# A change to a kernel

A Trainium2 kernel in raw Bass. Each change is traced through the code before it is run; then its result is given, and at the end why.

## The inputs

From the reference program:

~~~python
D_MODEL = 1024
BATCH = 1
SEQ = 512
DEPTH = 1
N_BRANCH = 4
MIX = D_MODEL // 4
ML_HEADS = 4
ML_DH = MIX // ML_HEADS
ML_CHUNK = 64
GLA_HEADS = 4
GLA_DH = MIX // GLA_HEADS
GLA_RANK = 16
GLA_TAU = 16.0
GLA_CHUNK = 16
CONF_WIDTH = 31
SC_WIDTH = 3
FFN_WIDTH = 3
FFN_HIDDEN = ((8 * D_MODEL // 3 + 255) // 256) * 256
EPS = 1e-6
IN_SPLITS = (
    ("ml_q", MIX), ("ml_k", MIX), ("ml_v", MIX), ("ml_o", MIX),
    ("ml_i", ML_HEADS), ("ml_f", ML_HEADS),
    ("gla_q", MIX), ("gla_k", MIX), ("gla_v", MIX), ("gla_r", MIX), ("gla_a", GLA_RANK),
    ("conf", 2 * MIX),
    ("sc", 3 * MIX),
    ("gate", N_BRANCH * D_MODEL),
)
IN_WIDTH = sum(w for _, w in IN_SPLITS)
POOL_WIDTH = D_MODEL // 2
POOL_GROUPS = 4
POOL_GROUP_DIM = POOL_WIDTH // POOL_GROUPS
POOL_WINDOWS = (2, 4, 8, 16)
N_HEADS = 8
HEAD_DIM = 64
ATTN_WIDTH = N_HEADS * HEAD_DIM
ROT_DIM = HEAD_DIM // 4
ROPE_THETA = 500000.0
IDX_HEADS = 8
IDX_DIM = 64
TOPK_MAX = 256
Q_BLOCK = 128
def setup_inputs(seed=0):
    out = dict(first_inputs(seed))
    for name, value in second_inputs(seed + 1).items():
        if name != "x":
            out[name + "_2"] = value
    return out
def setup_inputs(seed=0):
    import zlib
    import numpy as np
    out = dict(_drawn_inputs(seed))
    spreads = {}
    factors = {'tm_post_g': 3.066,
     'cm_post_g': 3.112,
     'ml_i_bias': 64.0,
     'ml_norm_g': 7.443,
     'gla_a_bias': 6.866,
     'gla_norm_g': 6.089,
     'conf_dw_b': 8.0,
     'conf_ln_g': 6.412,
     'conf_ln_b': 34.152,
     'conf_out_b': 25.09,
     'merge_gate_b': 8.0,
     'conv_b_2': 4.422,
     'norm_mix_g_2': 2.955,
     'norm_ffn_g_2': 3.384}
    for name, (base, spread) in spreads.items():
        noise = np.random.default_rng([zlib.crc32(name.encode()), seed]).standard_normal(out[name].shape)
        drawn = base * np.exp(spread * noise) if base else spread * noise
        out[name] = __import__('jax').numpy.asarray(drawn.astype(out[name].dtype))
    for name, factor in factors.items():
        out[name] = (out[name] * factor).astype(out[name].dtype)
    return out
~~~

## The kernel

This version passes the check below. Parts that the changes do not touch are left out, as marked.

~~~python
import numpy as np
import concourse.bass as bass
from concourse import mybir
from contextlib import ExitStack
FP32 = mybir.dt.float32
F32R = mybir.dt.float32r
U32 = mybir.dt.uint32
ALU = mybir.AluOpType
ACT = mybir.ActivationFunctionType
AX = mybir.AxisListType
P = 128
D = 1024
S = 512
# ... lines 14 to 38 left out
VECTORS = [
    [("c", 8), ("ada_b", 48), ("tm_pre_g", 8), ("tm_post_g", 8), ("cm_pre_g", 8), ("cm_post_g", 8), ("conf_out_b", 8)],
# ... lines 41 to 116 left out
GATE_OF = {"y3": "gate3", "y2": "gate2", "y0": "gate0", "y1": "gate1", "yp": "gp", "ya": "ga"}
ORDER = {0: tuple(range(8)), 1: tuple(range(8)), 2: (7, 0, 1, 2, 3, 4, 5, 6), 3: tuple(range(8))}
def program(nc, A, out):
    ctx = ExitStack()
    with ctx:
# ... lines 122 to 124 left out
        def sem(name):
            if name not in sems:
                sems[name] = ctx.enter_context(nc.semaphore(name))
            return sems[name]
# ... lines 129 to 135 left out
        y_lo = sb("y_lo", [P, 4, S], F32R)
# ... lines 137 to 147 left out
        work = sb("work", [P, WORK])
# ... lines 149 to 154 left out
                v = v.rearrange("p (a b) -> p a b", a=shape[0])
            if len(shape) == 3:
                v = v.rearrange("p (a b c) -> p a b c", a=shape[0], b=shape[1])
            return v
        def const(name):
            at, n = CONST_AT[name]
            return cst[:, at:at + n]
        def col(name, i=0, n=1):
            at = COLUMN[name]
            return par[:, at + i:at + i + n]
        ident = const("ident")
        x_tok, rows_in = area(0, TT, D), area(4096, len(VECTORS), P)
        ada_first = [area(4864 + UNIT * k, KT, 2 * P) for k in range(6)]
        gates, merged = area(0, KT, S), area(KT * S, KT, S)
        sc_z, sc_c, sc_acc = area(0, MT, 2 + S), area(1040, MT, S), area(2080, MT, S)
        cf_u, cf_s, cf_acc = area(4096, MT, 30 + S), area(5184, MT, S), area(6208, MT, S)
        R = 2 * KT * S
        ada_later = [area(R + UNIT * k, KT, 2 * P) for k in range(4)]
        def ada_place(n):
            return ada_first[n % 6] if n < 8 else ada_later[(n + 2) % 4]
        def ada_load(eng, n):
            eng.dma_start(ada_place(n), A["ada_w"][0][:, n * 2 * P:(n + 1) * 2 * P].rearrange("(k p) n -> p k n", p=P))\
               .then_inc(sem(f"ada_in{n % 8}"), 16)
        ADA_BY_PE = (2, 5)
        def summed(n):
            return n + 1 - sum(m < n for m in ADA_BY_PE)
        def vector_load(eng, g):
            r = 0
            for name, n in VECTORS[g]:
                base, _, tap = name.partition("/")
                a = A[base]
                if tap:
                    src = a[0, int(tap), :].rearrange("(t p) -> t p", p=P)
                elif len(a.shape) == 3:
                    src = a[0].rearrange("k (t p) -> (k t) p", p=P)
                else:
# ... lines 191 to 200 stand in the diff
        ml_rows = area(R + 4128, 6, S)
        ml_masked = sq
        gl_q, gl_k, gl_r, gl_v = area(R, MT, S), area(R + 1024, MT, S), area(R + 2048, MT, S), area(R + 3072, TT, MIX)
        gl_bs, gl_e, gl_kd = area(R + 4096, MT, S), area(R + 5120, 2, S), area(R + 6144, MT, S)
        gl_u, gl_ab = area(R + 4096, HD, NC), area(R + 6144, HD, NC)
        gl_sq, gl_at, gl_o = area(R + 8192, S), area(R + 8704, TT, P), area(R + 9216, S)
        gl_a = small[:, 128:128 + MT * NC]
        gl_kdt = sq
        hid, cbuf, ybuf = area(0, FT, S), area(FT * S, 2, 2, S), area(FT * S + 4 * S, KT, S)
        pool_t, pooled = area(0, 2, 16 + S), area(1584, POOL_G, 16 + S)
        iq, ik = area(4096, 4, S), area(6144, S)
        turned, turn_part = {"iq": area(6656, S), "ik": area(7168, S), "q": area(6656, S), "k": area(7168, S)}, area(7680, S)
        at_q, at_k, at_v = area(R, 4, S), area(R + 2048, 4, S), area(R + 4096, TT, S)
        masks = [area(R + 6144 + P * (qt * (qt + 1) // 2), (qt + 1) * P) for qt in range(TT)]
        at_s, at_pt, pool_w = area(R + 7424, 2, S), area(R + 8448, 2, S), area(R + 7424, POOL_G, P)
        o_tok, gain_final = area(0, TT, D), area(FT * S + 8 * S, D)
        c_act, ml_gt, ml_mt, ml_d, ml_ms = small[:, 0:8], small[:, 48:64], small[:, 64:80], (small[:, 96:100], small[:, 32:36]), small[:, 100:116]
        one = small[:, 249:250]
        rstd_tok = small[:, 250:250 + TT]
        acc = tbuf[:, 0, :]
        squared = area(0, KT, S)
        scaled = area(FT * S + 4 * S, 2, 2, S)
        iw_t, at_m, at_sum = small[:, 16:48], small[:, 192:208], small[:, 208:224]
        fin_s, eps = small[:, 224:236], small[:, 255:256]
        loaded = [sem("w_loaded0"), sem("w_loaded1")]
        hi_done = sem("w_hi_done")
        parted = [sem("w_parted0"), sem("w_parted1")]
        w_used = sem("w_used")
        full = [sem(f"bank_full{b}") for b in range(8)]
        read = [sem(f"bank_read{b}") for b in range(8)]
        def wait_full(eng, t, i=0):
            s, n, step = t.full
            eng.wait_ge(s, n + i * step)
        def wait_read(eng, t, i=0):
            eng.wait_ge(read[t.bank], t.n + i)
        def wait_free(pe, t, i=0):
# ... lines 237 to 251 left out
        U, unit = {}, 0
        for name, n in [("sc", 3), ("conf", 2), ("ifa", 1), ("ml", 4), ("gate3", 4), ("y3", 1), ("gla", 4),
                        ("gate2", 4), ("y2", 1), ("gate0", 4), ("y0", 1), ("gate1", 4), ("y1", 1),
                        ("wo", 4), ("up1", FT), ("down1", FT // 2),
# ... lines 256 to 276 left out
        tiles, T = Tiles(), {}
# ... lines 278 to 314 left out
        take("y2", GEMM, 8)
        for b in (0, 1):
            take(f"gate{b}", GEMM, 8)
            take(f"y{b}", GEMM, 8)
            if b == 0:
                take("ada1", AUX)
        take("wo", GEMM, 8)
        take("ss1", HOLD)
        take("ss2", HOLD)
        take("up1", GEMM, 4, FT // 2)
# ... lines 325 to 353 left out
        for name, per, step in [(n, 2, 1) for n in ("sc", "conf", "ml", "gla", "gate0", "gate1", "gate2", "gate3", "wo", "pool", "q", "k",
                                                    "v", "iq", "gp", "ga", "wo2")] + \
                [("up1", 2, 2), ("up2", 2, 2), ("ifa", 1, 1), ("ikw", 1, 1), ("yp", 4, 1), ("ya", 4, 1)] + \
# ... lines 357 to 367 left out
        T["ada0"][0].full, T["ada1"][0].full = (sem("ada_turned"), 8, 0), (sem("ada_turned"), 24, 0)
# ... lines 369 to 371 left out
        def _(sp):
# ... lines 373 to 407 left out
            for n in range(8):
# ... lines 409 to 413 left out
                ada_load(sp, n)
# ... lines 415 to 426 left out
            row_unit(U["y2"], A["w_conf_out"][0], 0)
            column_units("gate0", w, C_GATE)
            row_unit(U["y0"], A["w_ml_out"][0], 0)
            column_units("gate1", w, C_GATE + D)
            row_unit(U["y1"], A["w_gla_out"][0], 0)
            column_units("wo", A["w_o"][0], 0)
# ... lines 433 to 478 left out
            ffn_units("2", A["w_up_2"][0], A["w_down_2"][0])
            for tt in range(TT):
                sp.wait_ge(sem("out_ready"), tt + 1)
                sp.dma_start(out[0, tt * P:(tt + 1) * P, :], o_tok[:, tt, :]).then_inc(sem("stored"), 16)
            sp.wait_ge(sem("stored"), 16 * TT)
        @block.gpsimd
        def _(pool):
            pool.dma_start(cst[:, :], A["consts"][:, 0:N_CONST]).then_inc(sem("consts_in"), 16)
            pool.dma_start(bias_if[:, 0:1], A["ml_i_bias"].rearrange("a h -> h a")).then_inc(sem("bias_in"), 16)
            pool.dma_start(bias_if[:, 1:2], A["ml_f_bias"].rearrange("a h -> h a")).then_inc(sem("bias_in"), 16)
            pool.dma_start(gl_low[:, S:S + MIX], A["gla_w_a2"][0]).then_inc(sem("bias_in"), 16)
            pool.memset(eps, EPS).then_inc(sem("eps_set"), 1)
            pool.memset(one, 1.0).then_inc(sem("eps_set"), 1)
            wait_full(pool, T["xT"][KT - 1])
            pool.memset(sc_z[:, :, 0:2], 0.0).then_inc(sem("pads"), 1)
            wait_full(pool, T["ada0"][0])
            pool.memset(cf_u[:, :, 0:30], 0.0).then_inc(sem("pads"), 1)
            def lo(u):
                pool.wait_ge(hi_done, u + 1)
                pool.tensor_tensor(w_lo[u % 2][:, :], raw[u % 2][:, :], w_hi[u % 2][:, :].bitcast(FP32), ALU.subtract)\
                    .then_inc(parted[u % 2], 1)
            for u in range(IFA + 1):
                lo(u)
            for u in range(U["y3"] + 1, U["gate2"] + 1):
                lo(u)
            for k in range(2):
                wait_read(pool, T["gla"][4 + k])
            for n in (2, 1):
                wait_read(pool, T["ml_qk"][MH * TT - n])
            for n in range(MT * TT):
                t, j = divmod(n, TT)
                if n:
                    wait_full(pool, T["gl_u"][n - 1])
                for hh in range(2):
                    h = 2 * t + hh
                    pool.tensor_tensor(tbuf[:, hh, :].rearrange("p (c d) -> p c d", c=CPT),
# ... lines 515 to 521 stand in the diff
                with pool.Fori(0, FT // 2) as i:
                    for k in range(2):
                        pool.wait_ge(sem("silu" + n), i * 2 + k + 1)
                        conv_done(k, 1, i)
                        pool.tensor_tensor(work[:, bass.ds(i * (2 * S) + k * S, S)], cbuf[:, k, 0, :], cbuf[:, k, 1, :],
                                           ALU.mult).then_inc(sem("hid" + n), 1)
            def conv1_done(k, part, i):
                wait_read(pool, T["up1"][2 * k + part], i)
            def conv2_done(k, part, i):
                pool.wait_ge(sem("conv2"), i * 4 + (2 * k + part + 1))
            hidden("1", conv1_done)
            pool.wait_ge(sem("ss4_sum"), 1)
            pool.dma_start(pool_w[:, :, :], A["pool_w_2"][0].rearrange("g c d -> c g d")).then_inc(sem("pool_w_in"), 16)
            pool.dma_start(cst[:, N_CONST - 2 * S:N_CONST], A["consts"][:, N_CONST:]).then_inc(sem("rope_in"), 16)
            pool.memset(pooled[:, :, 0:16], 0.0).then_inc(sem("pads"), 1)
            def scaled_gate(name, cc):
                wait_read(pool, T[name][cc])
                pool.tensor_tensor(gates[:, cc, :], gates[:, cc, :], rstd[:, :], ALU.mult).then_inc(sem(f"{name}_scaled"), 1)
            for u in (U["v"] + 1, U["gp"], U["gp"] + 1):
                lo(u)
            for name, after in (("gp", "yp"), ("ga", "ya")):
                for c in range(4):
                    if c or name == "ga":
                        lo(U[name] + c + 1)
                    for k in range(2):
                        scaled_gate(name, 2 * c + k)
                lo(U[after] + 1)
                lo(U[after] + 2)
            for u in range(U["wo2"] + 1, U["up2"] + 1):
                lo(u)
            pool.wait_ge(sem("x_ready"), 4 * KT)
            pool.dma_start(gain_final, A["norm_final_g_2"].partition_broadcast(P)).then_inc(sem("gain_in"), 16)
            hidden("2", conv2_done)
        @block.scalar
        def _(act):
            ch = Chain(act, "act_step")
# ... lines 558 to 577 left out
            def rsqrt(t):
                wait_full(act, t)
                ch.link(act.activation(rstd[:, :], bank[t.bank][:, :], ACT.Ln, bias=eps))
                act.activation(rstd[:, :], rstd[:, :], ACT.Exp, scale=-0.5).then_inc(read[t.bank], 1)
            hn = [0]
            def norm_hi(shift=None):
                for c in range(KT):
# ... lines 585 to 587 left out
                    act.activation(h_hi[:, c, :], tbuf[:, c % 2, :], ACT.Identity, bias=b).then_inc(sem("h_hi"), 1)
# ... lines 589 to 597 left out
            def gate_step(name, c, bias, u, used):
                split(u + 1)
                for k in range(2):
# ... lines 601 to 603 left out
                    out_of(T[name][cc], gates[:, cc, :], ACT.Sigmoid, **({} if bias is None else {"bias": col("merge_gate_b", bias + cc)}))
# ... lines 605 to 635 left out
            act.activation(ml_rows[0:MH, 0, :], bank[t.bank][0:MH, :], ACT.Identity, bias=bias_if[:, 0:1])
            ch.link(act.activation(ml_rows[0:MH, 1, :], bank[t.bank][32:32 + MH, :], ACT.Identity, bias=bias_if[:, 1:2]))
            ch.link(act.activation(ml_rows[0:MH, 2, :], ml_rows[0:MH, 1, :], ACT.Abs))
            ch.link(act.activation(ml_rows[0:MH, 2, :], ml_rows[0:MH, 2, :], ACT.Exp, scale=-1.0))
            release(act.activation(ml_rows[0:MH, 2, :], ml_rows[0:MH, 2, :], ACT.Ln, bias=1.0), t)
# ... lines 641 to 649 left out
            def raw_gate(name, cc, bias=None):
                out_of(T[name][cc], gates[:, cc, :], ACT.Identity, **({} if bias is None else {"bias": col("merge_gate_b", bias + cc)}))
# ... lines 652 to 657 left out
            def ml_decay(h, j, n):
# ... lines 659 to 662 left out
                ins = act.activation(tbuf[:, n % 2, 0:P], ml_masked[:, h % 2, j * P:(j + 1) * P], ACT.Exp, bias=g)
                if j < TT - 1:
                    ins = act.activation(tbuf[:, n % 2, P:S - j * P], bank[T["ml_d"][h].bank][:, (j + 1) * P:S], ACT.Exp, bias=g)
# ... lines 666 to 683 left out
            out_of(T["gate3"][KT - 1], gates[:, KT - 1, :], ACT.Sigmoid, bias=col("merge_gate_b", 4 * KT - 1))
            split(U["y3"] + 1)
            for c in range(2):
                act.wait_ge(sem("cf_scaled"), c + 1)
                ch.link(act.activation(cf_acc[:, c, :], cf_acc[:, c, :], ACT.Silu, bias=col("conf_ln_b", c)))
# ... lines 689 to 691 left out
            ch.link(act.activation(ml_ms, ml_ms, ACT.Ln, scale=1.0 / HD, bias=eps))
# ... lines 693 to 697 left out
            for c in range(MT):
                t = T["gl_z"][c]
                wait_full(act, t)
                ch.link(act.activation(gl_e[:, c, :], bank[t.bank][:, :], ACT.Abs, bias=col("gla_a_bias", c)))
                ch.link(act.activation(gl_e[:, c, :], gl_e[:, c, :], ACT.Exp, scale=-1.0))
                act.activation(gl_e[:, c, :], gl_e[:, c, :], ACT.Ln, bias=1.0).then_inc(sem("gl_ln"), 1)
# ... lines 704 to 706 left out
            act.wait_ge(sem("y_lo"), 6)
# ... lines 708 to 716 left out
                        out_of(T["gla"][2 + k], gl_k[:, k, :], ACT.Copy)
                    split(u + 3)
                    act.wait_ge(sem("gl_scaled"), c)
                act.activation(gl_e[:, 0, :], gl_bs[:, c, :], ACT.Exp, scale=TAU)
                act.activation(gl_e[:, 1, :], gl_bs[:, c, :], ACT.Exp, scale=-TAU)
                act.activation(gl_kd[:, c, :], gl_kd[:, c, :], ACT.Exp, scale=TAU)
                act.activation(gl_a[:, c * NC:(c + 1) * NC], gl_bs[:, c, GC - 1::GC], ACT.Exp, scale=TAU).then_inc(sem("gl_exp"), 1)
            split(u + 4)
            for c in range(2):
                out_of(T["gla"][6 + c], gl_r[:, c, :], ACT.Silu)
            def gate2(tiles):
                for cc in tiles:
                    if cc % 2 == 0:
                        split(U["gate2"] + cc // 2 + 1)
                    wait_read(act, T["y3"][cc])
                    raw_gate("gate2", cc, 2 * KT)
            def gla_squares(c):
                t = T["gl_o"][c]
                wait_full(act, t)
                if c:
                    act.wait_ge(sem("y_src"), 4 + c)
                    wait_full(act, T["gl_ms"][c - 1])
                act.activation(gl_o, bank[t.bank][:, :], ACT.Copy)
                release(act.activation(gl_sq, bank[t.bank][:, :], ACT.Square), t)
            gate2(range(5))
            log_and_exp()
            gla_squares(0)
            rsqrt(T["gl_ms"][0])
            gate2(range(5, KT))
            open_gates("gate2")
            log_and_exp()
            gla_squares(1)
            rsqrt(T["gl_ms"][1])
            split(U["y2"] + 1)
            act.wait_ge(w_used, U["y2"] + 1)
            for k in range(2):
# ... lines 753 to 763 stand in the diff
                    ada_more(b, c)
                split(U[f"y{b}"] + 1)
                ada_more(b, 4)
            def merged_hi(n):
                for c in range(KT):
                    act.wait_ge(sem("added"), KT * n + c + 1)
                    act.activation(h_hi[:, c, :], merged[:, c, :], ACT.Copy).then_inc(sem("h_hi"), 1)
            def summed_square(n, src):
                return act.activation(squared[:, n, :], src, ACT.Square)
            log_and_exp()
            merged_hi(2)
            for c in range(4):
                split(U["wo"] + c + 1)
                for n in (2 * c, 2 * c + 1):
                    t = T["wo"][n]
                    wait_full(act, t)
                    act.activation(ybuf[:, n, :], bank[t.bank][:, :], ACT.Copy)
                    summed_square(n, bank[t.bank][:, :]).then_inc(read[t.bank], 1)
            rsqrt(T["ss1"][0])
            squares(1)
            rsqrt(T["ss2"][0])
            norm_hi(3 * KT)
            def ffn(n, taps, bias):
                up, down = U["up" + n], U["down" + n]
                deferred = n == "2"
                def part_hi(d, i=0):
                    act.wait_ge(sem("hid" + n), 2 * d + 3 + i * 2)
                    if d >= 2:
                        act.wait_ge(w_used, down + d - 1 + i)
                    k = 2 * (d % 2)
                    act.activation(y_hi[:, k:k + 2, :].rearrange("p a b -> p (a b)"), work[:, bass.ds(i * (2 * S) + d * 2 * S, 2 * S)],
                                   ACT.Copy).then_inc(sem("down_hi" + n), 1)
                def up_units(i, last=False):
                    for k in range(2):
                        split(up + k + 1, i * 2, 2)
                        if last:
                            part_hi(k)
                        act.wait_ge(sem("hid" + n), i * 2 + 1)
                        for part in range(2):
# ... lines 803 to 811 left out
                            if bias:
                                kw["bias"] = par[:, bass.ds(i * 2 + (COLUMN[bias] + part * FT + k), 1)]
# ... lines 814 to 852 left out
            ch.link(act.activation(rstd_tok, bank[t.bank][:, 0:TT], ACT.Ln, bias=eps))
# ... lines 854 to 903 left out
            def at_exponentials(n):
                N = (n // NH2 + 1) * P
                act.wait_ge(sem("at_max"), n + 1)
                act.activation(at_s[:, n % 2, 0:N], at_s[:, n % 2, 0:N], ACT.Exp, bias=at_m[:, n % 16:n % 16 + 1],
# ... lines 908 to 969 left out
            ch.link(act.activation(r, r, ACT.Ln, scale=1.0 / D, bias=eps))
            act.activation(r, r, ACT.Exp, scale=-0.5).then_inc(sem("fin_rstd"), 1)
        @block.tensor
        def _(pe):
            def weights_ready(u, i=0):
                pe.wait_ge(parted[u % 2], u // 2 + 1 + i)
            def three(dst, u, at, n, hi, lo, first, last):
                s = u % 2
                pe.matmul(dst, w_hi[s][:, at:at + n], hi, start=first, stop=False)
                pe.matmul(dst, w_hi[s][:, at:at + n], lo, start=False, stop=False)
                return pe.matmul(dst, w_lo[s][:, at:at + n], hi, start=False, stop=last)
            def three_v(dst, u, at, n, hi, lo, first, last):
                s = u % 2
                pe.matmul(dst, hi, w_hi[s][:, at:at + n], start=first, stop=False)
                pe.matmul(dst, lo, w_hi[s][:, at:at + n], start=False, stop=False)
                return pe.matmul(dst, hi, w_lo[s][:, at:at + n], start=False, stop=last)
            def ada_columns(t, n, first):
                if n == first:
                    wait_free(pe, t)
                alone = n in ADA_BY_PE
                if alone:
                    pe.wait_ge(sem(f"ada_in{n}"), 16)
                    pe.wait_ge(sem("c_act"), 1)
                else:
                    pe.wait_ge(sem("ada_summed"), summed(n))
                for k in range(2):
                    at = 2 * (n - first) + k
                    for r in range(KT if alone else 1):
                        mm = pe.matmul(bank[t.bank][:, at:at + 1], ada_place(n)[:, r, k * P:(k + 1) * P],
                                       c_act[:, r:r + 1] if alone else one, start=r == 0, stop=r == KT - 1 or not alone)
                mm.then_inc(sem("ada_turned"), 1)
# ... lines 1001 to 1024 left out
            def token_unit(u, tl, first=0):
                weights_ready(u)
                for n, t in enumerate(tl, first):
# ... lines 1028 to 1036 left out
            def turn(t, parts):
                wait_free(pe, t)
                for at, src in parts:
# ... lines 1040 to 1052 left out
            def mean_of_sum(t, parts):
                wait_free(pe, t)
                for n, src in enumerate(parts):
                    mm = pe.matmul(bank[t.bank][:, :], const("ones_d"), src, start=n == 0, stop=n == len(parts) - 1)
# ... lines 1057 to 1071 left out
            for n in range(8):
                ada_columns(T["ada0"][0], n, 0)
# ... lines 1074 to 1131 left out
            def branch_unit(name, k0, n):
                pe.wait_ge(sem("y_lo"), n)
                column_unit(U[name], T[name], 2, y_hi[:, k0:k0 + 2, :], y_lo[:, k0:k0 + 2, :])
# ... lines 1135 to 1179 left out
                pe.wait_ge(sem("gl_state"), c + 1)
                for k in range(1, NC):
                    for hh in range(2):
                        rows = slice(hh * HD, (hh + 1) * HD)
                        mm = pe.matmul(bank[o.bank][rows, k * GC:(k + 1) * GC], gl_u[rows, :, k - 1], gl_q[rows, c, k * GC:(k + 1) * GC],
                                       start=False, stop=k == NC - 1, skip_group_check=True)
                return mm
            def gla_result(c, tile):
                gla_scores(2 * c)
                gla_scores(2 * c + 1)
                column_part("gate2", tile, 0, 4)
                wait_free(pe, T["gl_o"][c])
                gla_within(2 * c)
                column_part("gate2", tile, 4, KT)
                gla_within(2 * c + 1)
                done(gla_before(c), T["gl_o"][c])
            def gla_mean_square(c):
                wait_read(pe, T["gl_o"][c])
                t = T["gl_ms"][c]
                wait_free(pe, t)
                done(pe.matmul(bank[t.bank][:, :], const("ones_head"), gl_sq, start=True, stop=True), t)
            for c in range(MT):
                wait_read(pe, T["gl_kdT"][c])
            for n in range(TT):
                gla_states(n)
            gla_result(0, 4)
            gla_states(TT)
            gla_mean_square(0)
            for n in range(TT + 1, 2 * TT):
                gla_states(n)
            gla_result(1, 7)
            gla_mean_square(1)
            branch_unit("y2", 2, 4)
            for k in range(2):
                for c in range(4):
                    column_unit(U[f"gate{k}"] + c, T[f"gate{k}"][2 * c:2 * c + 2])
# ... lines 1216 to 1227 stand in the diff
            mean_of_sum(T["ss1"][0], (acc, squared[:, KT - 1, :]))
            mean_square(T["ss2"][0])
            def ffn(n):
                up, down = U["up" + n], U["down" + n]
                if n == "1":
                    column_unit(up, T["up1"][0:2], fresh=True)
                else:
                    column_unit(up, T["up2"][0:1], fresh=True)
                    pe.wait_ge(sem("sq_added"), 18)
                    pe.wait_ge(sem("x5_sq"), 8)
                    mean_of_sum(T["ss5"][0], (acc, squared[:, KT - 1, :]))
                    column_unit(up, T["up2"][1:2], at=1)
                column_unit(up + 1, T["up" + n][2:4])
                with pe.Fori(1, FT // 2) as i:
                    for k in range(2):
                        column_unit(up + k, T["up" + n][2 * k:2 * k + 2], j=i)
                def down_unit(d, i=0, first=False, last=False):
                    u = down + d
                    weights_ready(u, i)
                    pe.wait_ge(sem("down_lo" + n), d + 1 + i * 2)
                    for c in (READ_FIRST if last else range(KT)):
                        t = T["down" + n][c]
                        if first:
                            wait_free(pe, t)
                        for q in range(2):
                            k = 2 * (d % 2) + q
                            mm = three(bank[t.bank][:, :], u, q * D + c * P, P, y_hi[:, k, :], y_lo[:, k, :],
                                       first and q == 0, last and q == 1)
                        if last:
                            done(mm, t)
                    if not last:
                        mm.then_inc(w_used, 1)
                down_unit(0, first=True)
                down_unit(1)
                with pe.Fori(0, 4) as i:
                    for d in (2, 3):
# ... lines 1264 to 1270 left out
            def fresh_units(u, tl, ks, first):
                for k in ks:
                    pe.wait_ge(sem("h_ready"), hseen[0] + k + 1)
                    for n, t in enumerate(tl):
                        if first:
# ... lines 1276 to 1279 left out
                    first = False
# ... lines 1281 to 1329 left out
            def fill_part(f):
                name, n, k0 = fill(f)
                if name == "yp":
                    if n == 0:
                        pe.wait_ge(sem("y_lo"), 8 + POOL_G)
                    column_unit(U[name] + n // 4, [T[name][n]], 4, y_hi, y_lo, at=n % 4)
# ... lines 1336 to 1385 left out
            pe.wait_ge(sem("y_lo"), 8 + POOL_G + TT)
            for c in range(2):
                column_unit(U["ya"] + c, T["ya"][4 * c:4 * c + 4], 4, y_hi, y_lo)
# ... lines 1389 to 1396 left out
        def _(dve):
            ch = Chain(dve, "dve_step")
            def lo(u, i=0):
                dve.wait_ge(hi_done, u + 1 + i)
                dve.tensor_tensor(w_lo[u % 2][:, :], raw[u % 2][:, :], w_hi[u % 2][:, :].bitcast(FP32), ALU.subtract)\
                   .then_inc(parted[u % 2], 1)
# ... lines 1403 to 1419 left out
            def y_lo_of(src, k, n):
                dve.wait_ge(sem("y_hi"), n)
                dve.tensor_tensor(y_lo[:, k, :], src, y_hi[:, k, :].bitcast(FP32), ALU.subtract).then_inc(sem("y_lo"), 1)
# ... lines 1423 to 1428 left out
            def ada_sum(n, unit):
                dve.wait_ge(sem(f"ada_in{n % 8}"), 16 * (n // 8 + 1))
                ch.link(dve.tensor_scalar(unit[:, 0, :], unit[:, 0, :], c_act[:, 0:1], None, ALU.mult))
                for k in range(1, KT):
                    ins = dve.scalar_tensor_tensor(out=unit[:, 0, :], in0=unit[:, k, :], scalar=c_act[:, k:k + 1], in1=unit[:, 0, :],
                                                   op0=ALU.mult, op1=ALU.add)
                    if k < KT - 1:
                        ch.link(ins)
                ins.then_inc(sem("ada_summed"), 1)
# ... lines 1438 to 1440 left out
            for n in range(8):
# ... lines 1442 to 1444 left out
                if n not in ADA_BY_PE:
                    ada_sum(n, ada_place(n))
# ... lines 1447 to 1564 left out
                if step == VALUES_AT + 1:
                    for hh in range(2):
                        ml_divide(hh)
                for hh in range(2):
                    ml_weights(h + hh, j, 2 * step + hh)
                if step % 2 == 0:
                    lo(U["gate3"] + step // 2 + 1)
                if step < CF_MEAN_AT:
                    conf_taps(25 + 2 * step, 27 + 2 * step)
                if step == CF_MEAN_AT - 1:
                    dve.wait_ge(ch.sem, ch.n)
                    for c in range(2):
                        dve.nop().then_inc(sem("cf_conv"), 1)
                if step == CF_MEAN_AT:
                    conf_center()
                    for hh in range(2):
                        ml_mask(2 + hh)
                if step == CF_VAR_AT + 1:
                    wait_read(dve, T["cf_var"][0])
                    for c in range(2):
                        dve.scalar_tensor_tensor(out=cf_acc[:, c, :], in0=cf_acc[:, c, :], scalar=col("conf_ln_g", c), in1=rstd[:, :],
                                                 op0=ALU.mult, op1=ALU.mult).then_inc(sem("cf_scaled"), 1)
            for hh in range(2):
                ml_divide(2 + hh)
            for h in range(MH):
                wait_read(dve, T["ml_n"][h])
            hv = ml_h[:, :, :].rearrange("p i (h e) -> p (i h) e", h=MH)
            h2 = ml_p[:, 0, 0:2, :].rearrange("p a (b e) -> p (a b) e", e=HD)
            ch.link(dve.tensor_tensor(h2, hv, hv, ALU.mult))
            dve.tensor_reduce(ml_ms, h2, AX.X, ALU.add).then_inc(sem("ml_ms"), 1)
            for k in range(2):
                y_lo_of(cf_acc[:, k, :], 2 + k, 3 + k)
            gn = [0]
            def product(c):
                return rstd[:, :] if c % 3 == 2 else tbuf[:, c % 3, :]
            def add(t, c):
# ... lines 1601 to 1607 stand in the diff
                    if GATE_OF[name] in ("gate2", "gp", "ga") or name == "y3" and c < KT - 1:
                        dve.wait_ge(sem(f"{GATE_OF[name]}_open"), c + 1)
                    else:
                        wait_read(dve, T[GATE_OF[name]][c])
                    dst = merged[:, c, :] if first else product(c)
                    if not first and gn[0] >= 2:
                        dve.wait_ge(sem("added"), gn[0] - 1)
# ... lines 1615 to 1620 stand in the diff
                    add(T[name][KT - 1], KT - 1)
            gated("y3", first=True)
            dve.wait_ge(sem("ml_rs"), 1)
            dve.tensor_tensor(hv, hv, ml_ms.unsqueeze(2).broadcast_to([P, TT * MH, HD]), ALU.mult).then_inc(sem("ml_normed"), 1)
            for c in range(MT):
                t = T["gl_z"][c]
                dve.wait_ge(sem("gl_ln"), c + 1)
                release(dve.tensor_scalar(gl_bs[:, c, :], bank[t.bank][:, :], col("gla_a_bias", c), 0.0, ALU.add, ALU.min), t)
                wait_read(dve, t)
                ch.link(dve.tensor_tensor(gl_bs[:, c, :], gl_bs[:, c, :], gl_e[:, c, :], ALU.subtract))
                ch.link(dve.tensor_tensor_scan(gl_bs[:, c, :], const("chunk_reset"), gl_bs[:, c, :], 0.0, ALU.mult, ALU.add))
                b = gl_bs[:, c, :].rearrange("p (n k) -> p n k", k=GC)
                dve.tensor_tensor(gl_kd[:, c, :].rearrange("p (n k) -> p n k", k=GC), b[:, :, GC - 1:GC].broadcast_to([P, NC, GC]), b,
                                  ALU.subtract).then_inc(sem("gl_bs"), 1)
            for c in range(MT):
                t = T["ml_hT"][c]
                wait_full(dve, t)
                wait_read(dve, T["ml"][6 + c])
                release(dve.scalar_tensor_tensor(out=ml_q[:, c, :], in0=bank[t.bank][:, :], scalar=col("ml_norm_g", c), in1=ml_o[:, c, :],
                                                 op0=ALU.mult, op1=ALU.mult), t)
                wait_read(dve, t)
                dve.nop().then_inc(sem("y_src"), 1)
            for k in range(2):
                y_lo_of(ml_q[:, k, :], k, 5 + k)
            for c in range(2):
                for k in (0, 2):
                    wait_read(dve, T["gla"][k + c])
            for c in range(MT):
                dve.wait_ge(sem("gl_exp"), c + 1)
                ch.tick(dve.tensor_tensor(gl_q[:, c, :], gl_q[:, c, :], gl_e[:, 0, :], ALU.mult))
                dve.tensor_tensor(gl_kd[:, c, :], gl_kd[:, c, :], gl_k[:, c, :], ALU.mult).then_inc(sem("gl_kd"), 1)
                ins = dve.tensor_tensor(gl_k[:, c, :], gl_k[:, c, :], gl_e[:, 1, :], ALU.mult)
                ins.then_inc(sem("gl_ks"), 1)
                dve.wait_ge(sem("gl_ks"), c + 1)
                dve.nop().then_inc(sem("gl_scaled"), 1)
            for c in range(2):
# ... lines 1657 to 1662 left out
                release(dve.tensor_copy(gl_kdt[:, c, :], bank[t.bank][:, :]), t)
            dve.memset(gl_at[:, :, :], 0.0).then_inc(sem("gl_zero"), 1)
            dve.memset(gl_a[:, 0:1], 0.0)
            dve.memset(gl_a[:, NC:NC + 1], 0.0).then_inc(sem("gl_zero"), 1)
            dve.wait_ge(sem("gl_zero"), 2)
            def gla_norm(c):
                wait_read(dve, T["gl_ms"][c])
                ch.link(dve.scalar_tensor_tensor(out=gl_o, in0=gl_o, scalar=col("gla_norm_g", c), in1=rstd[:, :], op0=ALU.mult, op1=ALU.mult))
                wait_read(dve, T["gla"][6 + c])
                dve.tensor_tensor(gl_k[:, c, :], gl_o, gl_r[:, c, :], ALU.mult).then_inc(sem("y_src"), 1)
            for c in range(MT):
                if c:
                    wait_full(dve, T["gl_o"][c - 1])
                for j in range(TT):
                    if c == 0 and j in (1, 3):
                        lo(U["gate2"] + (j + 1) // 2)
                    t = T["gl_u"][c * TT + j]
                    wait_full(dve, t)
                    release(dve.tensor_copy(gl_u[:, :, j * CPT:(j + 1) * CPT].rearrange("p e k -> p k e"),
                                            bank[t.bank][:, :].rearrange("p (k e) -> p k e", k=CPT)), t)
                ch.link(dve.tensor_copy(gl_ab[:, :, :], gl_a[:, c * NC:(c + 1) * NC].unsqueeze(1).broadcast_to([P, HD, NC])))
                for j in range(TT):
                    wait_read(dve, T["gl_u"][c * TT + j])
                flat = lambda a: a.rearrange("p e k -> p (e k)")
                dve.tensor_tensor_scan(flat(gl_u[:, :, :]), flat(gl_ab[:, :, :]), flat(gl_u[:, :, :]), 0.0, ALU.mult, ALU.add)\
                   .then_inc(sem("gl_state"), 1)
                if c:
                    gla_norm(0)
                for hh in range(2):
                    n = 2 * c + hh
                    if n == 1:
                        lo(U["gate2"] + 3)
                    t = T["gl_a"][n]
                    wait_full(dve, t)
                    if n:
                        dve.wait_ge(sem("gl_at_used"), n)
# ... lines 1699 to 1721 stand in the diff
            ch.tick(dve.scalar_tensor_tensor(out=gain[:, 2, :], in0=mod[:, 4 * KT:5 * KT], scalar=1.0, in1=col("cm_pre_g", 0, KT),
                                             op0=ALU.add, op1=ALU.mult))
            ch.tick(dve.tensor_tensor(gain[:, 3, :], mod[:, 5 * KT:6 * KT], col("cm_post_g", 0, KT), ALU.mult))
            dve.wait_ge(ch.sem, ch.n)
            an = [0]
            def add_square(n):
                if n > 1:
                    dve.wait_ge(sem("sq_added"), an[0])
                dve.tensor_tensor(acc, squared[:, 0, :] if n == 1 else acc, squared[:, n, :], ALU.add).then_inc(sem("sq_added"), 1)
                an[0] += 1
            wait_read(dve, T["wo"][0])
            for n in range(1, KT - 1):
                wait_read(dve, T["wo"][n])
                add_square(n)
            def residual(ss, k, order):
                wait_read(dve, T[ss][0])
                for n in range(KT + 1):
                    if n < KT:
                        c = order[n]
                        ch.tick(dve.scalar_tensor_tensor(out=ybuf[:, c, :], in0=ybuf[:, c, :], scalar=gain[:, k, c:c + 1], in1=rstd[:, :],
                                                         op0=ALU.mult, op1=ALU.mult))
                    if n:
                        c = order[n - 1]
                        dve.wait_ge(ch.sem, ch.n - (1 if n < KT else 0))
                        dve.tensor_tensor(x[:, c, :], x[:, c, :], ybuf[:, c, :], ALU.add).then_inc(sem("x_ready"), 1)
            residual("ss1", 1, ORDER[1])
            norm_lo("ss2", gain[:, 2, :], 3 * KT)
            def ffn(n, taps):
                up, down = U["up" + n], U["down" + n]
                deferred = n == "2"
                def part_lo(d, i=0):
                    dve.wait_ge(sem("down_hi" + n), d + 1 + i)
                    k = 2 * (d % 2)
                    flat = lambda a: a[:, k:k + 2, :].rearrange("p a b -> p (a b)")
                    dve.tensor_tensor(flat(y_lo), work[:, bass.ds(i * (2 * S) + d * 2 * S, 2 * S)], flat(y_hi).bitcast(FP32),
                                      ALU.subtract).then_inc(sem("down_lo" + n), 1)
# ... lines 1758 to 1852 left out
            def pooled_lo(g):
# ... lines 1854 to 1856 left out
                ins = dve.scalar_tensor_tensor(out=y_lo[:, g, :], in0=bank[t.bank][:, :], scalar=col("pool_scale_2", g),
                                               in1=y_hi[:, g, :].bitcast(FP32), op0=ALU.mult, op1=ALU.subtract)
                ins.then_inc(sem("y_lo"), 1)
                dve.wait_ge(sem("y_lo"), 8 + g + 1)
# ... lines 1861 to 1981 left out
            def at_lo(qt):
# ... lines 1983 to 1985 left out
                dve.tensor_tensor(y_lo[:, :, tok], bank[t.bank][:, :].rearrange("p (a b) -> p a b", a=4), y_hi[:, :, tok].bitcast(FP32),
                                  ALU.subtract).then_inc(sem("y_lo"), 1)
                dve.wait_ge(sem("y_lo"), 8 + POOL_G + qt + 1)
# ... lines 1989 to 2052 left out
_INS = ["x", "c", "ada_w", "ada_b", "tm_pre_g", "tm_post_g", "cm_pre_g", "cm_post_g", "w_in", "ml_i_bias", "ml_f_bias", "ml_norm_g",
        "w_ml_out", "gla_w_a2", "gla_a_bias", "gla_norm_g", "w_gla_out", "conf_dw_w", "conf_dw_b", "conf_ln_g", "conf_ln_b",
        "w_conf_out", "conf_out_b", "sc_dw_w", "w_sc_out", "merge_gate_b", "w_o", "ffn_w_up", "ffn_dw_w", "ffn_w_down",
# ... lines 2056 to 2071 left out
~~~

## The check

Each version is built for the chip and then run in the instruction-level simulator with its race detector on. The run must end, and the outputs must be finite and agree with the reference within bounds. A version can fail by a data race, a semaphore race, a deadlock, NaN or inf, wrong values, a read of memory that it has not written, or a refusal by the build. The simulator fills memory that was never written with NaN and refuses most reads of bytes that still belong to an earlier tile.

## Change 1, to the kernel above

~~~diff
--- before.py
+++ after.py
@@ -191,10 +191,10 @@
                     src = a[0].rearrange("(t p) -> t p", p=P)
                 eng.dma_start(rows_in[r:r + n, g, :], src).then_inc(sem(f"vec_in{g}"), 16)
                 r += n
-        ADA_LOADED = {(0, 0): (8, 9), (0, 1): (10, 11), (0, 2): (12, 13), (0, 4): (14, 15),
-                      (1, 0): (16, 17), (1, 1): (18, 19), (1, 2): (20, 21), (1, 3): (22, 23)}
-        ADA_TURNED = {(0, 2): (8, 9), (0, 3): (10, 11), (0, 4): (12, 13),
-                      (1, 1): (14, 15), (1, 2): (16, 17), (1, 3): (18, 19), (1, 4): (20, 21)}
+        ADA_LOADED = {(0, 0): (10, 11), (0, 1): (12,), (0, 2): (13, 14), (0, 3): (15, 16),
+                      (1, 0): (17,), (1, 1): (18, 19), (1, 2): (20, 21), (1, 3): (22, 23)}
+        ADA_TURNED = {(0, 1): (8,), (0, 2): (9, 10), (0, 3): (11, 12),
+                      (1, 0): (13,), (1, 1): (14, 15), (1, 2): (16, 17), (1, 3): (18, 19)}
         ml_q, ml_k, ml_o = area(R, MT, S), area(R + 1024, MT, S), area(R + 2048, MT, S)
         ml_v = area(R + 3072, TT, MH * VW)
         ml_p, ml_h, ml_nm = area(R + 4128, 2, TT, S), area(R + 8224, TT, MIX), area(7232, S)
@@ -515,7 +515,8 @@
                                        gl_v[:, j, h * HD:(h + 1) * HD].unsqueeze(1).broadcast_to([P, CPT, HD]),
                                        const("chunk_of").unsqueeze(2).broadcast_to([P, CPT, HD]), ALU.mult)\
                         .then_inc(sem("gl_placed"), 1)
-            for u in range(U["y2"], U["up1"] + 1):
+            lo(U["y2"])
+            for u in range(U["wo"] + 1, U["up1"] + 1):
                 lo(u)
             def hidden(n, conv_done):
                 pool.nop().then_inc(sem("hid" + n), 1)
@@ -753,11 +754,12 @@
                 y_split(gl_k[:, k, :], 2 + k, 5 + k)
             def ada_more(b, c):
                 for n in ADA_LOADED.get((b, c), ()):
-                    if n == 8:
-                        act.wait_ge(sem("y_lo"), 8)
                     if n >= 12:
                         act.wait_ge(sem("ada_turned"), n - 3)
                     ada_load(act, n)
+            act.wait_ge(sem("y_lo"), 8)
+            for n in (8, 9):
+                ada_load(act, n)
             for b, used in ((0, "y2"), (1, "y0")):
                 for c in range(4):
                     gate_step(f"gate{b}", c, b * KT, U[f"gate{b}"] + c, used)
@@ -1216,12 +1218,10 @@
                     for p in ADA_TURNED.get((k, c), ()):
                         ada_columns(T["ada1"][0], p, 8)
                 branch_unit(f"y{k}", 2 * k, 6 + 2 * k)
-                for p in ADA_TURNED[(k, 4)]:
-                    ada_columns(T["ada1"][0], p, 8)
             for c in range(4):
                 column_unit(U["wo"] + c, T["wo"][2 * c:2 * c + 2], fresh=c == 0)
-                if c == 2:
-                    for p in (22, 23):
+                if c >= 2:
+                    for p in (16 + 2 * c, 17 + 2 * c):
                         ada_columns(T["ada1"][0], p, 8)
             pe.wait_ge(sem("sq_added"), 6)
             wait_read(pe, T["wo"][7])
@@ -1601,7 +1601,7 @@
                 wait_read(dve, t)
                 gn[0] += 1
                 dve.tensor_tensor(merged[:, c, :], merged[:, c, :], product(c), ALU.add).then_inc(sem("added"), 1)
-            def gated(name, bias=None, first=False):
+            def gated(name, bias=None, first=False, low_at=None):
                 for c in range(KT):
                     t = T[name][c]
                     wait_full(dve, t)
@@ -1615,6 +1615,8 @@
                     ins = dve.scalar_tensor_tensor(out=dst, in0=bank[t.bank][:, :], scalar=0.0 if bias is None else col(bias, c),
                                                    in1=gates[:, c, :], op0=ALU.add, op1=ALU.mult)
                     release(ins, t)
+                    if low_at and c == 3:
+                        lo(low_at)
                     if not first and c:
                         add(T[name][c - 1], c - 1)
                 if not first:
@@ -1699,23 +1701,36 @@
                     release(dve.copy_predicated(gl_at[:, :, :], const("block_causal").bitcast(U32).unsqueeze(1).broadcast_to([P, TT, P]),
                                                 bank[t.bank][:, :].rearrange("p (a b) -> p a b", a=TT)), t)
             gla_norm(1)
-            gated("y2", "conf_out_b")
+            gated("y2", "conf_out_b", low_at=U["gate0"])
             for k in range(2):
                 y_lo_of(gl_k[:, k, :], 2 + k, 7 + k)
-            for n in range(8, 14):
-                ada_sum(n, ada_place(n))
-            gated("y0")
-            for n in range(14, 22):
-                ada_sum(n, ada_place(n))
-            gated("y1")
+            def sums(*parts):
+                for n in parts:
+                    ada_sum(n, ada_place(n))
+            lo(U["gate0"] + 1)
+            lo(U["gate0"] + 2)
+            sums(8, 9)
+            lo(U["gate0"] + 3)
+            sums(10, 11)
+            lo(U["y0"])
+            sums(12)
+            gated("y0", low_at=U["gate1"])
+            lo(U["gate1"] + 1)
+            sums(13, 14)
+            lo(U["gate1"] + 2)
+            sums(15, 16)
+            lo(U["gate1"] + 3)
+            sums(17, 18)
+            lo(U["y1"])
+            sums(19)
+            gated("y1", low_at=U["wo"])
             def merged_lo():
                 for c in range(KT):
                     hn[0] += 1
                     dve.wait_ge(sem("h_hi"), hn[0])
                     dve.tensor_tensor(h_lo[:, c, :], merged[:, c, :], h_hi[:, c, :].bitcast(FP32), ALU.subtract).then_inc(sem("h_ready"), 1)
             merged_lo()
-            for n in (22, 23):
-                ada_sum(n, ada_place(n))
+            sums(20, 21, 22, 23)
             ada_out(T["ada1"][0], 2 * KT, 4 * KT)
             wait_read(dve, T["ada1"][0])
             ch.tick(dve.tensor_tensor(gain[:, 1, :], mod[:, 2 * KT:3 * KT], col("tm_post_g", 0, KT), ALU.mult))
~~~

### Trace

1. The hunks, in order.
- `ADA_LOADED` / `ADA_TURNED`: new placement of ada units in the gate loops. Key `(k, 4)` is gone, and 20 and 21 leave the turned table.
- Pool: `lo` runs for `U["y2"]`, then `U["wo"]+1` to `U["up1"]`. This touches `w_lo`, `parted`.
- ScalarE: the `y_lo` wait and loads 8, 9 move before the gate loops.
- TensorE: the turn after each branch unit is removed. Units 20, 21 turn after `wo` c=2 and 22, 23 after c=3.
- VectorE: `gated` gains `low_at`. `lo` runs for gate0 through the first `wo` unit. The sums are regrouped, and 20 to 23 come after `merged_lo`.

2. Unit numbers from the `U` list: sc 0, conf 3, ifa 5, ml 6, gate3 10, y3 14, gla 15, gate2 19, y2 23, gate0 24, y0 28, gate1 29, y1 33, wo 34, up1 38. Pool now covers 23 and 35..38. VectorE covers 24 (in `gated("y2")`), 25, 26, 27, 28, 29 (in `gated("y0")`), 30, 31, 32, 33, 34. Each unit from 23 to 38 gets exactly one `parted` increment.

3. Could VectorE's `lo(24)` wait for a split that sits behind ScalarE's new `act.wait_ge(sem("y_lo"), 8)`? The body of `split` is left out, so its argument has to be read from its uses. VectorE calls `lo(U["gate2"] + 3)` (unit 22) at n == 1, before copying score tile 1. ScalarE's `gate2(range(5))` ends with `split(U["gate2"] + 3)`, and `gla_squares(0)` then waits for `gl_o[0]`, which needs score tile 1. The kernel passes, so `split(n)` must split unit n itself; were it unit n-1, that wait would never end. Hence `split(U["y2"] + 1)` splits unit 24 before the `y_lo` wait, and `lo(24)` finds `hi_done` at 25. That suspicion closes.

4. Early loads 8 and 9: places `ada_later[2]` and `[3]`, floats R+4096 to R+8192, formerly `gl_u` and `gl_ab`. `y_lo` at 8 comes after VectorE's `gla_norm(1)` and both `y_lo_of(gl_k...)`. TensorE's reads of `gl_u` end with `gl_o[1]`, which `gla_squares(1)` waited for. Loads 10 and 11 cover `gl_q`, `gl_k`, `gl_r`, `gl_v`, whose readers are behind the same waits. Closed.

5. Waits in the gate loops, with place reuse `ada_turned >= n - 3`.
- First: `lo(25)` and `lo(26)` need ScalarE's gate0 steps 0 and 1. Sums 8, 9 follow. Load 12 needs count 9, given by the turn of 8 after unit 25.
- `lo(27)` is behind load 12 only, and sum 8 precedes it. `lo(28)` is behind loads 13, 14 (counts 10, 11), and sums 9, 10 precede it.
- Middle: loads 15, 16 need counts 12, 13; units 11, 12 are turned after unit 27, and their sums precede `gated("y0")`. `lo(31)` is behind load 17 (count 14), and sum 13 precedes it.
- Last: `lo(32)` is behind loads 18, 19 (count 16, sum 15 done). `lo(33)` is behind 20, 21 (count 18, sum 17 done). Loads 22, 23 need counts 19, 20, and sum 19 precedes `gated("y1")`.
No cycle appears. `ada_turned` still rises in order of n and reaches 24 after `wo` c=3.

6. `parted` now takes increments from two engines: 33 from VectorE and 35 from Pool, 34 from VectorE and 36 from Pool. Pool's `lo(35)` waits for `hi_done` 36, from a split that overwrites `w_hi[1]`. That split must follow TensorE's use of unit 33, whose `weights_ready` needed VectorE's increment. The body of `split` is left out, but the same handoff already occurs between VectorE's 21 and Pool's 23. No fault is shown.

7. The late use of units 20 to 23 needs its addresses. `ada_place(n)` for n >= 8 is `ada_later[(n + 2) % 4]`: 20 → place 2, 21 → place 3, 22 → place 0, 23 → place 1. R = 2·8·512 = 8192. A unit of shape `KT, 2 * P` takes 2048 floats. The value of `UNIT` is left out; with the packed 2048, place 2 is 12288..14336 and place 3 is 14336..16384.

8. What does ScalarE write during `wo`? `ybuf` is `area(FT * S + 4 * S, KT, S)`. `FFN_HIDDEN` is (2730+255)//256·256 = 2816, so FT = 22 and the start is 11264 + 2048 = 13312. `ybuf[:, 0, :]` is 13312..13824, which is rows r = 4 and 5 of unit 20 in place 2. `ybuf[:, 1, :]` is its rows 6 and 7. `ybuf[:, 2..5, :]` is 14336..16384, the whole of unit 21. A somewhat larger `UNIT` would shift place 2 up and keep the overlap.

9. Is the overlap ordered? ScalarE runs `wait_full(act, t)` and then `act.activation(ybuf[:, n, :], bank[t.bank][:, :], ACT.Copy)`. For n = 0 this needs only TensorE's unit 34, which needs `parted` for 34 (set inside `gated("y1")`) and `h_ready` from `merged_lo`. VectorE starts `sums(20, 21, 22, 23)` after `merged_lo`. `ada_sum(20)` reads `unit[:, k, :]` for k = 4..7 and then signals `ada_summed`. Between `h_ready` and ScalarE's write nothing waits for `ada_summed`, for `ada_in4`, or for `ada_turned` 21. The `w_used` waits that go with the splits concern weight units only.

10. The TensorE side confirms it. The `wo` loop issues units 34, 35 and 36, and only `if c >= 2` turns 20 and 21. So tiles 0 to 5 are full by the time unit 20 is turned, and ScalarE may have written `ybuf` 0..5 over both units. Unit 21's row 0, which TensorE reads in the turn, is also under `ybuf[:, 2, :]`.

11. Before the change, 20 and 21 were summed before `gated("y1")` and turned at `(1, 4)`, ahead of every `wo` matmul, so tile 0's full count covered both reads. Only 22 and 23 stayed late; they lie in 8192..12288, below 13312. `squared` at 0..4096 misses all four places. The move of 20 and 21 past the first `wo` tiles removes exactly that order.

12. The same bytes are also written by load DMAs 20 and 21. Only VectorE waits for their completion, inside `ada_sum`. ScalarE issued them, but the Trainium skill's DMA page makes the full semaphore count the sign that data has landed, so issuing is no order for the later `ybuf` write. This is a second unordered pair on the same bytes.

13. Weighing: coverage of the units, the `y_lo` wait and the turned counts close, and no hang appears. The fault is the reuse of 13312..16384 floats of `work`: ScalarE's `ybuf` evacuations of `wo` are unordered against VectorE's sums of units 20 and 21, TensorE's turns of them, and their loads. The missing order holds on every schedule. Wrong modulation values could follow, but the race detector should meet the unordered accesses first. The forecast is a data race in SBUF.

Verdict before the run: it fails with a data race (chance of passing: 4 in 100).

### Result

The version failed with a data race.

~~~text
RaceCondition: Single-core race (core 0)
WRITE(work) without proper synchronization with prior op READ(work) which is DVE instruction #446, but this WRITE is only synchronized with DVE instructions through #441.
Prior Instruction I-8837 : DVE TensorScalarPtr wait:S[dve_step]>=235 out=[dt.float32@work_set+12288:[[17936, 128], [1, 256]]] in=[dt.float32@work_set+13312:[[17936, 128], [1, 256]], dt.float32@small_set+4:[[256, 128], [1, 1]], dt.float32@work_set+12288:[[17936, 128], [1, 256]]] op0=AluOpType.mult reverse0=False op1=AluOpType.add reverse1=False apply_transpose=False is_tensor_scalar_addr=False is_scalar_tensor_tensor=True is_tensor_tensor_scan=False negate_second_output=False  update:S[dve_step]++1
Current Instruction I-1245 : ACT Activation wait:S[bank_full3]>=21 out=[dt.float32@work_set+13312:[[17936, 128], [1, 512]]] in=[dt.float32@bank3_set:[[512, 128], [1, 512]], 0, 1, 0] func=ActivationFunctionType.Copy 
~~~

## Trying a fix

Steps 8 to 11 found it: DVE #446 reads unit 20 at work 13312 while the ACT `ybuf` write, waiting for `bank_full3` 21, is ordered only through DVE #441. Units 20 and 21 must again be summed and turned before the first `wo` matmul.

~~~diff
--- before.py
+++ after.py
@@ -195,5 +195,5 @@
                       (1, 0): (17,), (1, 1): (18, 19), (1, 2): (20, 21), (1, 3): (22, 23)}
         ADA_TURNED = {(0, 1): (8,), (0, 2): (9, 10), (0, 3): (11, 12),
-                      (1, 0): (13,), (1, 1): (14, 15), (1, 2): (16, 17), (1, 3): (18, 19)}
+                      (1, 0): (13,), (1, 1): (14, 15), (1, 2): (16, 17), (1, 3): (18, 19), (1, 4): (20, 21)}
         ml_q, ml_k, ml_o = area(R, MT, S), area(R + 1024, MT, S), area(R + 2048, MT, S)
         ml_v = area(R + 3072, TT, MH * VW)
@@ -1219,9 +1219,10 @@
                         ada_columns(T["ada1"][0], p, 8)
                 branch_unit(f"y{k}", 2 * k, 6 + 2 * k)
+                for p in ADA_TURNED.get((k, 4), ()):
+                    ada_columns(T["ada1"][0], p, 8)
             for c in range(4):
                 column_unit(U["wo"] + c, T["wo"][2 * c:2 * c + 2], fresh=c == 0)
                 if c >= 2:
-                    for p in (16 + 2 * c, 17 + 2 * c):
-                        ada_columns(T["ada1"][0], p, 8)
+                    ada_columns(T["ada1"][0], 20 + c, 8)
             pe.wait_ge(sem("sq_added"), 6)
             wait_read(pe, T["wo"][7])
@@ -1723,5 +1724,5 @@
             sums(17, 18)
             lo(U["y1"])
-            sums(19)
+            sums(19, 20, 21)
             gated("y1", low_at=U["wo"])
             def merged_lo():
@@ -1731,5 +1732,5 @@
                     dve.tensor_tensor(h_lo[:, c, :], merged[:, c, :], h_hi[:, c, :].bitcast(FP32), ALU.subtract).then_inc(sem("h_ready"), 1)
             merged_lo()
-            sums(20, 21, 22, 23)
+            sums(22, 23)
             ada_out(T["ada1"][0], 2 * KT, 4 * KT)
             wait_read(dve, T["ada1"][0])
~~~

The full count of `wo` tile 0 now follows both turns, which wait for the sums and thus for the loads. Loads 20 and 21 need counts 17 and 18, whose sums come earlier, so no cycle appears. Units 22 and 23 end at 12288, below `ybuf`, and `ada_turned` still reaches 24. The remaining risk is a fault in left-out code or in later shared weight handoffs; it looks small. Chance of passing: 88 in 100.

The patched version passed the check.

The pass confirms that `sums(19, 20, 21)` and the turns at `(1, 4)` close the race; it was not run on a chip. That is a cure with the change's load schedule intact. It gives up the late sums and turns of 20 and 21, and restores a turn after `branch_unit`. "must again" overstates: turns right after unit 34, with a ScalarE wait for `ada_turned` at 22 before its first `ybuf` write, would also order them (not run). The respread of 22 and 23 was not tested alone.

## Why change 1 failed

Reused floats need an order from last reader to next writer; the printed code and the message show that it is missing here. Before the change, TensorE's program order gave it: the turns, which wait for `ada_summed`, stood ahead of `wo`. The Trainium skill's overview calls unsynchronised access by independent engines a real hazard, so a chip could sum `wo` output as `ada_w` (not run).

The trace in hindsight. Steps 8 and 9 decided it.

Step 13 is false in part: the evacuations are "unordered against" "TensorE's turns of them". Unit 20's turn reads only its row 0, 12288..12544, below `ybuf` at 13312. Only unit 21's turn overlaps, as step 10 says.

The result settles the packed `UNIT` of 2048 for place 2, left open in step 7. Step 3 inferred what `split` does, and step 6 rested on its waits too; that body stays left out. Step 12's second pair, loads 20 and 21 against `ybuf`, was not reported; the patched version lacks it, since both units are summed before `gated("y1", ...)` and turned before `wo`.

To carry over. When staged loads and their sums are moved later past other work, compute which floats each place covers and check that the next tenant of those floats, here `ybuf`, still waits for the last reader of each unit.
